# A change to a kernel

A Trainium2 kernel in Tile for eight cores. Each change is traced through the code before it is run; then its result is given, and at the end why.

## The inputs

From the reference program:

~~~python
D_MODEL = 1024
BATCH = 1
SEQ = 1024
DEPTH = 2
N_Q_A = 8
N_KV_A = 2
HEAD_DIM_A = 64
W_A = N_Q_A * HEAD_DIM_A
W_KV_A = N_KV_A * HEAD_DIM_A
WINDOW = 128
BLOCK = 128
N_HEADS_B = 4
HEAD_DIM_B = 128
W_B = N_HEADS_B * HEAD_DIM_B
N_HEADS_C = 4
DK_C = 128
DV_C = 256
WK_C = N_HEADS_C * DK_C
WV_C = N_HEADS_C * DV_C
GATE_RANK = 16
GATE_TEMP = 16.0
N_MEM = 256
N_HEADS_M = 4
HEAD_DIM_M = 128
W_M = N_HEADS_M * HEAD_DIM_M
CHUNK = 16
EPS = 1e-6
MASK_VALUE = -1e30
MIN_GATE = 1e-30
N_EVEN = (DEPTH + 1) // 2
N_ODD = DEPTH // 2
EVEN_SIZES = (W_A, W_KV_A, W_KV_A, W_A, W_B, W_B, W_B, W_B, W_B, W_M, W_M)
ODD_SIZES = (WK_C, WK_C, WV_C, WV_C, GATE_RANK, GATE_RANK, W_M, W_M)
EVEN_IN = sum(EVEN_SIZES)
ODD_IN = sum(ODD_SIZES)
MIX_EVEN = W_A + W_B + W_M
MIX_ODD = WV_C + W_M
kernel_name = "hybrid_bidir_swa_hgrn2_gla_mem"
_drawn_inputs = setup_float32
def setup_float32(seed: int = 0) -> dict:
    key = jax.random.key(0)
    ks = jax.random.split(key, 18)
    nrm = lambda k, shape, scale: jax.random.normal(k, shape, jnp.float32) * scale
    return {
        "x": nrm(ks[0], (BATCH, SEQ, D_MODEL), 1.0),
        "mem": nrm(ks[1], (BATCH, N_MEM, D_MODEL), 1.0),
        "norm_even": 1.0 + nrm(ks[2], (N_EVEN, D_MODEL), 0.02),
        "w_in_even": nrm(ks[3], (N_EVEN, D_MODEL, EVEN_IN), D_MODEL ** -0.5),
        "sink": nrm(ks[4], (N_EVEN, N_Q_A), 0.5),
        "lb_param": nrm(ks[5], (N_EVEN, 2, W_B), 0.5),
        "hgrn_norm": 1.0 + nrm(ks[6], (N_EVEN, W_B), 0.02),
        "w_out_even": nrm(ks[7], (N_EVEN, MIX_EVEN, D_MODEL), MIX_EVEN ** -0.5),
        "norm_odd": 1.0 + nrm(ks[8], (N_ODD, D_MODEL), 0.02),
        "w_in_odd": nrm(ks[9], (N_ODD, D_MODEL, ODD_IN), D_MODEL ** -0.5),
        "w_gate_up": nrm(ks[10], (N_ODD, 2, GATE_RANK, WK_C), GATE_RANK ** -0.5),
        "b_gate": nrm(ks[11], (N_ODD, 2, WK_C), 0.1),
        "gla_norm": 1.0 + nrm(ks[12], (N_ODD, WV_C), 0.02),
        "w_out_odd": nrm(ks[13], (N_ODD, MIX_ODD, D_MODEL), MIX_ODD ** -0.5),
        "mem_norm": 1.0 + nrm(ks[14], (D_MODEL,), 0.02),
        "w_mem_kv": nrm(ks[15], (DEPTH, D_MODEL, 2 * W_M), D_MODEL ** -0.5),
        "final_norm": 1.0 + nrm(ks[16], (D_MODEL,), 0.02),
    }
def setup_float32(seed=0):
    import zlib
    import numpy as np
    out = dict(_drawn_inputs(seed))
    spreads = {}
    factors = {'norm_even': 4.539,
     'sink': 8.0,
     'hgrn_norm': 6.768,
     'norm_odd': 3.461,
     'b_gate': 3.184,
     'gla_norm': 6.894,
     'mem_norm': 8.0,
     'final_norm': 2.858}
    for name, (base, spread) in spreads.items():
        noise = np.random.default_rng([zlib.crc32(name.encode()), seed]).standard_normal(out[name].shape)
        drawn = base * np.exp(spread * noise) if base else spread * noise
        out[name] = __import__('jax').numpy.asarray(drawn.astype(out[name].dtype))
    for name, factor in factors.items():
        out[name] = (out[name] * factor).astype(out[name].dtype)
    return out
def setup_inputs():
    return {k: jnp.asarray(v).astype(jnp.bfloat16) for k, v in setup_float32(0).items()}
~~~

## The kernel

This version passes the check below. Parts that the changes do not touch are left out, as marked.

~~~python
import numpy as np
from concourse import mybir, bass
from concourse.libnrt import (
    TRN2_NUM_CORES_PER_NODE,
    PhysicalAddress,
    get_dma_mask_from_physical,
    logical_to_physical_core_id,
)
from concourse.kernels.custom_comms.operand import DstId, remote_transfer
from concourse.kernels.custom_comms.mesh import tile_mesh_allgather_device
BF = mybir.dt.bfloat16
F32 = mybir.dt.float32
AF = mybir.ActivationFunctionType
ALU = mybir.AluOpType
AX = mybir.AxisListType
G8 = [list(range(8))]
NODE = TRN2_NUM_CORES_PER_NODE
NEG = -1e30
def input_shard_spec():
    return {}
def _phys(node_id_4):
    return [logical_to_physical_core_id(lg, node_id_4, trn_type="TRN2") for lg in range(NODE)]
# ... lines 23 to 25 left out
    for lg, ps in enumerate(phys_of):
        rank = lg % 8
        base = lg - rank
        tg = targets(rank)
# ... lines 30 to 43 left out
class Group:
    def __init__(self, tc, outs, n):
        self.tc, self.outs, self.n = tc, outs, n
        self.cm = tc.collective(replica_groups=G8, shared_outs=outs, sems=n + 1)
        self.cc = self.cm.__enter__()
        self.passed = self.cc.remote_sem_update_broadcast(self.cc.sems[n]).ins
    def send(self, i, targets, src_of, dst_of, engines=16, ns=None, wait=True):
        cc, tc = self.cc, self.tc
        same = _writes(0, targets, engines) == _writes(1, targets, engines)
        for arm in tc.SwitchCoreId([mybir.EngineType.Pool], n=NODE if same else 4 * NODE):
            rank, ws = _writes(arm.node_id_4 & 1, targets, engines)[arm.pa.phys]
            tr = []
            for t, pd, m in ws:
                pa = PhysicalAddress.from_phys(pd)
                tr.append(remote_transfer(
                    dst_ids=[DstId(rid=pa.rid, pnc=pa.pnc)], dma_engine_mask=m,
                    remote_sem=cc.sems[i].sem, src=src_of(rank, t), dst=dst_of(rank, t)))
            cc.remote_dma_fused(tr)
        if wait:
            self.wait(i, engines, ns)
    def wait(self, i, engines, ns=None):
        self.cc.wait_inc(self.cc.sems[i], engines, acquire=[self.outs[i]], expected_ns=ns)
    def gather(self, src, halves, dst_of, ns=None):
        cc, tc = self.cc, self.tc
        phys = [_phys(0), _phys(1)]
        for arm in tc.SwitchCoreId([mybir.EngineType.Pool], n=NODE if phys[0] == phys[1] else 4 * NODE):
# ... lines 70 to 72 left out
            if rank == 0:
                for i, n in ((0, 48), (1, 32), (2, 48)):
                    cc.wait_inc(cc.sems[i], n, acquire=[self.outs[i]], expected_ns=ns)
            else:
                ps, pd = pn[lg], pn[lg - rank]
# ... lines 78 to 80 left out
                for i, sl in [(0, halves[0]), (2, halves[1])] if rank < 4 else [(1, slice(None))]:
                    cc.remote_dma_fused([remote_transfer(
                        dst_ids=[DstId(rid=pa.rid, pnc=pa.pnc)], dma_engine_mask=m,
                        remote_sem=cc.sems[i].sem, src=src[:, sl], dst=dst_of(rank)[:, sl])])
    def close(self, ns=None):
        self.cc.wait_inc(self.cc.sems[self.n], self.passed.remote_sem_inc(), acquire=[self.outs[-1]], expected_ns=ns)
        self.cm.__exit__(None, None, None)
def p2p(tc, outs, targets, src_of, dst_of, engines=16, ns=None):
    g = Group(tc, outs, 1)
    g.send(0, targets, src_of, dst_of, engines, ns)
    g.close()
def _half(r):
    return [r - r % 4 + j for j in range(4)]
def _masks():
    s = np.arange(32)[:, None]
    t = np.arange(32)[None, :]
    out = []
    for l in range(5):
        par = (s >> (l + 1)) == (t >> (l + 1))
        sb, tb = (s >> l) & 1, (t >> l) & 1
        out.append(par & (sb == 0) & (tb == 1))
        out.append(par & (sb == 1) & (tb == 0))
    out += [s == t, np.zeros((32, 32), bool)]
    m = np.stack(out, 1).astype(np.float32)
    return np.tile(m, (4, 1, 1)).reshape(128, 12 * 32)
def kernel(tc, ins, outs):
# ... lines 107 to 111 left out
    DBG = globals().get("DBG")
    def dbg(name, ap):
        if DBG is not None:
            d = nc.dram_tensor("dbg_" + name, list(ap.shape), ap.dtype)
            nc.sync.dma_start(out=d.ap() if hasattr(d, "ap") and callable(d.ap) else d[:], in_=ap)
# ... lines 117 to 133 left out
    with tc.sbuf_pool(name="sb", bufs=1) as sb, tc.sbuf_pool(name="wk", bufs=2) as wk, \
            tc.psum_pool(name="ps", bufs=1) as pp:
        nct = [0]
        def T(shape, dt=BF, pool=sb, **k):
            nct[0] += 1
            return pool.tile(shape, dt, name=f"t{nct[0]}", **k)
        def big():
            return pp.tile([128, 512], F32, name="psbig", tag="big", bufs=4)
        def trp():
            return pp.tile([128, 8, 128], BF, name="pstr", tag="tr", bufs=2)
        dma = nc.sync.dma_start
        mm = nc.tensor.matmul
        V = nc.vector
        ACT = nc.scalar.activation
        P = nc.gpsimd
# ... lines 149 to 161 left out
        def wload(dst, src, off, n):
            dma(out=dst, in_=src[:, bass.ds(off, n)].rearrange("(k p) n -> p k n", p=128))
# ... lines 164 to 199 left out
        glb = T([128, 256])
# ... lines 201 to 230 left out
        def warm(n, cols=512):
            p = big()
            for _ in range(n):
                mm(p[:, 0:cols], lhsT=zt[:, 0:128], rhs=zt[:, 0:cols], start=True, stop=True)
        maskt = cb[:, 512:896].rearrange("p (l t) -> p l t", t=32)
        def rstd(ms, n, rmul=None):
            r = T([128, n], F32)
            v = T([128, n], F32)
            P.tensor_scalar(v[:], ms, 1e-6, None, op0=ALU.add)
            P.tensor_tensor(r[:], v[:], mhalf[:, 0:n], op=ALU.pow)
            if rmul is not None:
                V.tensor_tensor(r[:], r[:], rmul, op=ALU.mult)
            return r
# ... lines 244 to 249 left out
        ET = mybir.EngineType
# ... lines 251 to 258 left out
        def hilo_t(src):
            p = trp()
            for k in range(8):
                nc.tensor.transpose(p[:, k, :], src[:, k * 128:(k + 1) * 128], ident)
            return p
        def act_pr(p, go):
            pr = T([128, 8, 128], F32, wk, tag="pr")
            for k in range(8):
                ACT(pr[:, k], p[:, k], AF.Copy, scale=gcol[:, go + k:go + k + 1])
            return pr
        def hilo(p, go, hi, lo):
            pr = act_pr(p, go)
            ACT(hi, pr[:], AF.Copy)
            return lambda: P.tensor_tensor(lo, pr[:], hi, op=ALU.subtract)
        def sumsq(src, dst):
            junk = T([128, 1024], BF, wk, tag="junk", bufs=1)
            ACT(junk[:], src, AF.Square, scale=1.0 / 32, accum_out=dst)
        def xstat_a(b0, b1):
            V.tensor_scalar(vx[:, b0:b1], ssx[:, b0:b1], 1e-6, None, op0=ALU.add)
            P.tensor_tensor(rx[:, b0:b1], vx[:, b0:b1], mhalf[:, b0:b1], op=ALU.pow)
        def xstat_b(b0, b1):
            for b in range(b0, b1):
                V.tensor_scalar(diag[:, b], ident, rx[:, b:b + 1], None, op0=ALU.mult)
        g8 = gcol[:, 0:8].unsqueeze(2).to_broadcast([128, 8, 128])
        xps = []
        for b in range(4):
            p = trp() if b < 2 else pp.tile([128, 8, 128], BF, name="pstr2", tag="lv", bufs=2)
# ... lines 286 to 294 left out
        def lo_of(b, pr):
            bl = slice(b * 128, (b + 1) * 128)
            P.tensor_tensor(xL[:, :, bl], pr[:], xT[:, :, bl], op=ALU.subtract)
        def v_lo(b):
            pr = T([128, 8, 128], F32, wk, tag="pr")
            V.tensor_tensor(pr[:], xps[b][:], g8, op=ALU.mult)
            lo_of(b, pr)
# ... lines 302 to 304 left out
        def proj_g(pairs, m, n=512, every=2048):
            p = big()
            nl = len(pairs)
            c = 0
            for i, (w, rhs) in enumerate(pairs):
                for k in range(8):
                    mm(p[0:m, 0:n], lhsT=w(k), rhs=rhs(k), start=(i == 0 and k == 0), stop=(i == nl - 1 and k == 7))
                    c += n
                    if c >= every and not (i == nl - 1 and k == 7):
                        c = 0
                        yield
            return p
        def now(gen):
            while True:
                try:
                    next(gen)
                except StopIteration as e:
                    return e.value
        def proj(w, m, rhs, n=512):
            return now(proj_g([(w, rhs)], m, n))
        def rowbc(b0, n, rB):
            p = big()
            mm(p[:, 0:n * 128], lhsT=onesf[:], rhs=diag[:, b0:b0 + n].rearrange("p b t -> p (b t)"), start=True, stop=True)
            ACT(rB, p[:, 0:n * 128], AF.Copy)
        rB = T([128, 640], F32, sb, tag="rB")
        rh = T([128, 5], F32)
        def split(p, n, mul, rb, hi, lo):
            f = T([128, 512], F32, wk, tag="spl")
            V.scalar_tensor_tensor(f[:, 0:n], p[:, 0:n], mul, rb, op0=ALU.mult, op1=ALU.mult)
            ACT(hi, f[:, 0:n], AF.Copy)
            P.tensor_tensor(lo, f[:, 0:n], hi, op=ALU.subtract)
        class Filler:
            def __init__(self, fns):
                def chain():
                    for f in fns:
                        yield from f()
                        yield
                self.it = chain()
            def step(self, n):
                for _ in range(n):
                    if next(self.it, self) is self:
                        return
        class Scan:
            def __init__(self, qraw, Qs, Ks, fs, ksum, dv):
                self.qraw, self.Qs, self.Ks, self.tots, self.ksum, self.dv = qraw, Qs, Ks, fs, ksum, dv
                self.msk = T([128, 11, 4, 32], BF, wk, tag="msk", bufs=1)
                self.lv = {}
                self.pend = None
                self.split, self.kpool, self.late = False, False, []
                self.W = T([128, 2, 16], F32, wk, tag="Wend", bufs=1)
            def small(self, slot, K, Q):
                t = slot // 4
                if t not in self.lv:
                    self.lv[t] = pp.tile([128, 4, 4, 32], F32, name="lv", tag="lv", bufs=2)
                for c in range(4):
                    for b in range(4):
                        o = c * 128 + b * 32
                        mm(self.lv[t][32 * b:32 * b + 32, slot % 4, c, :], lhsT=K[:, o:o + 32], rhs=Q[:, o:o + 32], start=True, stop=True)
                if slot % 4 == 3 or slot == 10:
                    self.pend = (t, 4 if t < 2 else 3)
            def masks(self):
                if self.pend is not None:
                    t, n = self.pend
                    self.pend = None
                    src, eng = self.lv[t], V
                    if self.split and t < 2:
                        src, eng = T([128, 4, 4, 32], BF, wk, tag=f"PTa{t}", bufs=1), P
                        ACT(src[:], self.lv[t][:], AF.Copy)
                    go = lambda: eng.tensor_tensor(self.msk[:, 4 * t:4 * t + n], src[:, 0:n],
                                                   maskt[:, 4 * t:4 * t + n, :].unsqueeze(2).to_broadcast([128, n, 4, 32]), op=ALU.mult)
                    if self.split and t < 2:
                        self.late.append(go)
                    else:
                        go()
            def level(self, l, d):
                s = 1 << l
                n2 = 256 >> l
                K, Q, t = self.Ks[d], self.Qs[d], self.tots[d]
                if l < 5:
                    self.small(2 * l + d, K, Q)
                    if l == 4 and d == 1:
                        self.small(10, self.ksum, self.qraw)
                elif l < 7:
                    if l == 5 and d == 0:
                        self.abig = pp.tile([128, 4, 128], F32, name="abig", tag="lv", bufs=2)
                    abig = self.abig
                    w = 32 if l == 5 else 64
                    for c in range(4):
                        for e in range(0, 128, 2 * w):
                            se, te = (e, e + w) if d == 0 else (e + w, e)
                            mm(abig[se:se + w, c, te:te + w], lhsT=K[:, c * 128 + se:c * 128 + se + w],
                               rhs=Q[:, c * 128 + te:c * 128 + te + w], start=True, stop=True)
                if l == 7:
                    if d == 0:
                        self.p7 = big()
                    for j in range(2):
                        se, te = (2 * j, 2 * j + 1) if d == 0 else (2 * j + 1, 2 * j)
                        mm(self.p7[:, (2 * d + j) * 128:(2 * d + j + 1) * 128], lhsT=K[:, se * 128:se * 128 + 128],
                           rhs=Q[:, te * 128:te * 128 + 128], start=True, stop=True)
                if l == 7 and d == 1:
                    self.A7 = T([128, 4, 128], BF, wk, tag="A7", bufs=1)
                    ACT(self.A7[:].rearrange("p a b -> p (a b)"), self.p7[:], AF.Copy)
                tv = t[:].rearrange("p (n two) -> p n two", two=2)
                nt = T([128, n2], F32, wk, tag=f"tot{l}_{d}", bufs=1)
                (P if l < 4 else V).tensor_tensor(nt[:], tv[:, :, 0], tv[:, :, 1], op=ALU.mult)
                Kv = K[:].rearrange("p (n two s) -> p n two s", two=2, s=s)
                Qv = Q[:].rearrange("p (n two s) -> p n two s", two=2, s=s)
                ke, qe = (0, 1) if d == 0 else (1, 0)
                V.tensor_tensor(Kv[:, :, ke, :], Kv[:, :, ke, :], tv[:, :, 1 - ke].unsqueeze(2).to_broadcast([128, n2, s]), op=ALU.mult)
                V.tensor_tensor(Qv[:, :, qe, :], Qv[:, :, qe, :], tv[:, :, 1 - qe].unsqueeze(2).to_broadcast([128, n2, s]), op=ALU.mult)
                self.tots[d] = nt
            def end_state(self, Vv):
                dv, Ks, tots, W = self.dv, self.Ks, self.tots, self.W
                n = tots[0].shape[1]
                V.tensor_copy(W[:, 0, n - 1:n], tabt[:, 4:5])
                V.tensor_copy(W[:, 1, 0:1], tabt[:, 5:6])
                for j in range(n - 2, -1, -1) if n <= 4 else ():
                    V.tensor_tensor(W[:, 0, j:j + 1], W[:, 0, j + 1:j + 2], tots[0][:, j + 1:j + 2], op=ALU.mult)
                if n > 4:
                    V.tensor_tensor_scan(W[:, 0, n - 2::-1], tots[0][:, n - 1:0:-1], onesf[:, 0:n - 1], tabt[:, 4:5], ALU.mult, ALU.mult)
                V.tensor_tensor_scan(W[:, 1, 1:n], tots[1][:, 0:n - 1], onesf[:, 0:n - 1], tabt[:, 5:6], ALU.mult, ALU.mult)
                Kc = [T([128, 512], BF, wk, tag=f"Kc{d}", bufs=1) for d in range(2)]
                for d in range(2):
                    (P if d and self.kpool else V).tensor_tensor(Kc[d][:].rearrange("p (n s) -> p n s", n=n), Ks[d][:].rearrange("p (n s) -> p n s", n=n),
                                    W[:, d, 0:n].unsqueeze(2).to_broadcast([128, n, 512 // n]), op=ALU.mult)
                yield
                ptr = big()
                for d in range(2):
                    for c in range(4):
                        mm(ptr[:, c * 128:(c + 1) * 128], lhsT=Kc[d][:, c * 128:(c + 1) * 128], rhs=ident, start=(d == 0 and c == 0), stop=(d == 1 and c == 3))
                KT = T([128, 4, 128], BF, wk, tag="KT", bufs=1)
                ACT(KT[:].rearrange("p a b -> p (a b)"), ptr[:], AF.Copy)
                yield
                u = big()
                for c in range(4):
                    mm(u[:, 0:dv], lhsT=KT[:, c, :], rhs=Vv[:, c, :], start=(c == 0), stop=(c == 3))
                snd = T([128, dv], BF, sb, tag="snd")
                ACT(snd[:], u[:, 0:dv], AF.Copy)
                if not hasattr(self, "R"):
                    self.open_remote()
                self.grp.send(0, lambda r: [r ^ 4], lambda r, t: snd[:], lambda r, t: self.R[:], 8, 3000)
                self.grp.close()
            def open_remote(self):
                self.R = T([128, self.dv], BF, sb, tag="R")
                self.grp = Group(tc, [self.R[:]], 1)
            def finish_levels(self):
                Ks, Qs, tots = self.Ks, self.Qs, self.tots
                self.p8 = [big(), big()]
                for d in range(2):
                    for j in range(2):
                        s0, t0 = (j, 256) if d == 0 else (2 + j, 0)
                        mm(self.p8[d][:, j * 256:(j + 1) * 256], lhsT=Ks[d][:, s0 * 128:s0 * 128 + 128], rhs=Qs[d][:, t0:t0 + 256], start=True, stop=True)
                ab = T([128, 2], F32, wk, tag="ab")
                V.tensor_tensor(ab[:, 0:1], tots[0][:, 0:1], tabt[:, 6:7], op=ALU.mult)
                V.tensor_tensor(ab[:, 1:2], tots[1][:, 1:2], tabt[:, 7:8], op=ALU.mult)
                Qc = self.Qc = [T([128, 512], BF, wk, tag=f"Qc{d}", bufs=1) for d in range(2)]
                A7 = self.A7
                A8 = T([128, 8, 128], BF, wk, tag="A8", bufs=1)
                ACT(A8[:, 0:4].rearrange("p a b -> p (a b)"), self.p8[0][:], AF.Copy)
                V.tensor_copy(A8[:, 4:8].rearrange("p a b -> p (a b)"), self.p8[1][:])
                for d, sl, sc in ((0, slice(0, 256), tabt[:, 5:6]), (0, slice(256, 512), ab[:, 0:1]),
                                  (1, slice(0, 256), ab[:, 1:2]), (1, slice(256, 512), tabt[:, 4:5])):
                    V.tensor_scalar(Qc[d][:, sl], Qs[d][:, sl], sc, None, op0=ALU.mult)
                self.off = {(0, 1): A7[:, 0], (2, 3): A7[:, 1], (1, 0): A7[:, 2], (3, 2): A7[:, 3],
                            (0, 2): A8[:, 0], (0, 3): A8[:, 1], (1, 2): A8[:, 2], (1, 3): A8[:, 3],
                            (2, 0): A8[:, 4], (2, 1): A8[:, 5], (3, 0): A8[:, 6], (3, 1): A8[:, 7]}
            def assemble(self):
                abig, msk = self.abig, self.msk
                for sl in range(11):
                    for b in range(4):
                        mm(abig[32 * b:32 * b + 32, :, 32 * b:32 * b + 32], lhsT=ident[:, 32 * b:32 * b + 32],
                           rhs=msk[:, sl], start=(sl == 0), stop=(sl == 10))
                self.A = T([128, 4, 128], BF, wk, tag="Acomb", bufs=1)
                ACT(self.A[:], abig[:], AF.Copy)
            def out_local(self, Vv, nears=(True, False), chunks=(0, 1, 2, 3)):
                dv, per = self.dv, 512 // self.dv
                if nears[0]:
                    self.pt = [big() for _ in range(4 // per)]
                self.po = [self.pt[c // per][:, (c % per) * dv:(c % per + 1) * dv] for c in range(4)]
                for near in nears:
                    for c in chunks:
                        for s in range(4):
                            if (s // 2 == c // 2) == near:
                                mm(self.po[c], lhsT=self.A[:, c, :] if s == c else self.off[(s, c)], rhs=Vv[:, s, :],
                                   start=(near and s % 2 == 0 and c % per == 0), stop=False)
            def out_remote(self, gate_of, mix_of, rscale):
                self.out_remote_mm()
                self.out_remote_norm(gate_of, mix_of, rscale)
            def out_remote_mm(self, chunks=(0, 1, 2, 3)):
                per = 512 // self.dv
                for c in chunks:
                    for d in range(2):
                        mm(self.po[c], lhsT=self.Qc[d][:, c * 128:(c + 1) * 128], rhs=self.R[:], start=False, stop=(d == 1 and c % per == per - 1))
            def out_remote_norm(self, gate_of, mix_of, rscale):
                dv = self.dv
                ss = T([128, 4], F32, wk, tag="ss4")
                for c in range(4):
                    junk = T([128, dv], BF, wk, tag="junk2")
                    ACT(junk[:], self.po[c], AF.Square, scale=dv ** -0.5, accum_out=ss[:, c:c + 1])
                for c0 in (0, 2):
                    r = rstd(ss[:, c0:c0 + 2], 2, None if rscale is None else rscale[:, c0:c0 + 2])
                    for c in (c0, c0 + 1):
                        V.scalar_tensor_tensor(mix_of(c), self.po[c], r[:, c - c0:c - c0 + 1], gate_of(c), op0=ALU.mult, op1=ALU.mult)
        def pv(PTs, Vs, n, gate, mix):
            p = big()
            ni = len(PTs)
            pvw = p[:, 0:ni * n].rearrange("p (i d) -> p i d", i=ni)
            for i in range(ni):
                for j in range(len(PTs[i])):
                    mm(pvw[:, i], lhsT=PTs[i][j], rhs=Vs[i][j], start=(j == 0), stop=(j == len(PTs[i]) - 1))
            yield
            V.tensor_tensor(mix, p[:, 0:ni * n].rearrange("p (i d) -> p i d", i=4), gate, op=ALU.mult)
        class MemAttn:
            SC = 128.0 ** -0.5
            def __init__(self, qs, l):
                self.qs, self.l, self.vm = qs, l, Vm[l]
                self.den = T([128, 4], F32, wk, tag="denm")
                self.PT = [None] * 4
                self.gd = T([128, 4, 128], F32, wk, tag="gdm", bufs=1)
            def scores(self, i2):
                p = big()
                pairs = [(0, 0)] if len(self.qs) == 1 else [(0, 0), (0, 1), (1, 0)]
                for i in range(2):
                    q0 = (i2 * 2 + i) * 128
                    for n, (a, c) in enumerate(pairs):
                        mm(p[:, i * 256:(i + 1) * 256], lhsT=self.qs[a][:, q0:q0 + 128], rhs=KmT[self.l][c][:], start=(n == 0), stop=(n == len(pairs) - 1))
                yield
                mx = T([128, 2], F32, wk, tag="mxm")
                V.reduce_max(mx[:], p[:].rearrange("p (i k) -> p i k", i=2), axis=AX.X)
                nm = T([128, 2], F32, wk, tag="nmm")
                V.tensor_scalar(nm[:], mx[:], -self.SC, None, op0=ALU.mult)
                yield
                Pm = T([128, 2, 256], BF, wk, tag="Pm")
                for i in range(2):
                    ACT(Pm[:, i], p[:, i * 256:(i + 1) * 256], AF.Exp, scale=self.SC, bias=nm[:, i:i + 1], accum_out=self.den[:, i2 * 2 + i:i2 * 2 + i + 1])
                yield
                t = trp()
                for i in range(2):
                    for mb in range(2):
                        nc.tensor.transpose(t[:, i * 2 + mb, :], Pm[:, i, mb * 128:(mb + 1) * 128], ident)
                PT = T([128, 4, 128], BF, wk, tag="PTm")
                ACT(PT[:], t[:, 0:4], AF.Copy)
                for i in range(2):
                    self.PT[i2 * 2 + i] = [PT[:, i * 2], PT[:, i * 2 + 1]]
            def prep(self, rscale, gate):
                rr = T([128, 4], F32, wk, tag="rr")
                V.reciprocal(rr[:], self.den[:])
                if rscale is not None:
                    V.tensor_tensor(rr[:], rr[:], rscale, op=ALU.mult)
                V.tensor_tensor(self.gd[:], gate, rr[:].unsqueeze(2).to_broadcast([128, 4, 128]), op=ALU.mult)
            def finish(self, mix):
                yield from pv(self.PT, [[self.vm[:, 0], self.vm[:, 1]]] * 4, 128, self.gd[:], mix)
# ... lines 557 to 561 left out
        def zmm(d, h):
            sl = slice(h * 256, (h + 1) * 256)
            for k in range(8):
                mm(zp[d][:, sl], lhsT=wZ[:, k, d * 128:(d + 1) * 128], rhs=xT[:, k, sl], start=(k == 0), stop=(k == 7))
# ... lines 566 to 592 left out
        for d in range(2):
            Q = T([128, 512], BF, sb, tag=f"Q{d}")
# ... lines 595 to 615 left out
        def f_iB():
            for i2 in range(2):
                p = big()
                for i in (2 * i2, 2 * i2 + 1):
                    for k in range(8):
                        mm(p[:, (i % 2) * 128:(i % 2) * 128 + 128], lhsT=xT[:, k, i * 128:(i + 1) * 128], rhs=wV[:, k, 64:192], start=(k == 0), stop=(k == 7))
                yield
                for i in (2 * i2, 2 * i2 + 1):
                    ACT(V0[:, i], p[:, (i % 2) * 128:(i % 2) * 128 + 128], AF.Copy, scale=rh[:, i:i + 1])
        def f_halo_stat():
            xstat_b(4, 5)
            rowbc(4, 1, rB[:, 512:640])
            yield
        def f_bias():
            for e in range(2):
                b = T([128, 384])
                V.tensor_scalar(b[:], cb[:, 128:512], tabt[:, e:e + 1], None, op0=ALU.mult)
                ed = T([128, 2, 128])
                V.tensor_scalar(ed[:, 0], b[:, 0:128], tabt[:, 2:3], None, op0=ALU.add)
                V.tensor_scalar(ed[:, 1], b[:, 256:384], tabt[:, 3:4], None, op0=ALU.add)
                biasv.append((b, ed))
            V.tensor_copy(sk[:], sinkb[:])
            yield
        def two(c0):
            w = lambda k: wQ[:, k, c0:c0 + 128]
            return [(w, xr), (w, xl)]
        def f_qA():
            p = yield from proj_g(two(0), 128, 512, 1024)
            split(p, 512, 0.125, rB[:, 0:512], qAh, qAl)
        def f_kA():
            p = yield from proj_g(two(128), 128, 512, 1024)
            split(p, 512, 1.0, rB[:, 0:512], kAh[:, 128:640], kAl[:, 128:640])
        def f_kAh():
            w = lambda k: wQ[:, k, 128:256]
            p = yield from proj_g([(w, lambda k: xT[:, k, 512:640]), (w, lambda k: xL[:, k, 512:640])], 128, 128)
            split(p, 128, 1.0, rB[:, 512:640], kAh[:, 0:128], kAl[:, 0:128])
            P.tensor_copy(kAh[:, 640:768], kAh[:, 0:128])
            P.tensor_copy(kAl[:, 640:768], kAl[:, 0:128])
        def f_vA():
            p = big()
            for i in range(5):
                for k in range(8):
                    mm(p[:, i * 64:(i + 1) * 64], lhsT=xT[:, k, i * 128:(i + 1) * 128], rhs=wV[:, k, 0:64], start=(k == 0), stop=(k == 7))
                if i == 2:
                    yield
            yield
            for i in range(4):
                ACT(Va[:, i + 1], p[:, i * 64:(i + 1) * 64], AF.Copy, scale=rx[:, i:i + 1])
            ACT(Va[:, 0], p[:, 256:320], AF.Copy, scale=rx[:, 4:5])
            ACT(Va[:, 5], p[:, 256:320], AF.Copy, scale=rx[:, 4:5])
        def f_qM():
            p = yield from proj_g(two(256), 128)
            yield
            split(p, 512, 1.0, rB[:, 0:512], qMh[:], qMl)
        ssm = T([128, 2], F32)
        mlo = [None] * 2
        def mem_block(b):
            mlo[b] = hilo(hilo_t(memx[:, b]), 8, mT[:, :, b * 128:(b + 1) * 128], mL[:, :, b * 128:(b + 1) * 128])
        dgm = T([128, 2, 128], F32)
        def mem_stat_a():
            for b in range(2):
                sumsq(memx[:, b], ssm[:, b:b + 1])
        def mem_stat_p():
            v = T([128, 2], F32)
            P.tensor_scalar(v[:], ssm[:], 1e-6, None, op0=ALU.add)
            P.tensor_tensor(rm[:], v[:], mhalf[:, 0:2], op=ALU.pow)
        def mem_stat():
            for b in range(2):
                V.tensor_scalar(dgm[:, b], ident, rm[:, b:b + 1], None, op0=ALU.mult)
        def mem_bc():
            rmB = env["rmB"] = T([128, 256], F32)
            p = big()
            mm(p[:, 0:256], lhsT=onesf[:], rhs=dgm[:].rearrange("p b t -> p (b t)"), start=True, stop=True)
            ACT(rmB[:], p[:, 0:256], AF.Copy)
# ... lines 690 to 701 left out
        def f_vm(l):
            p = big()
            for mb in range(2):
                for k in range(8):
                    mm(p[:, mb * 128:mb * 128 + 128], lhsT=mT[:, k, mb * 128:(mb + 1) * 128], rhs=wvm[:, k, l, :], start=(k == 0), stop=(k == 7))
            yield
            for mb in range(2):
                ACT(Vm[l][:, mb], p[:, mb * 128:mb * 128 + 128], AF.Copy, scale=rm[:, mb:mb + 1])
        def gate_into(dst, p, scale):
            tg = T([128, 384], F32, wk, tag="tg")
            ACT(tg[:], p[:, 0:384], AF.Tanh, scale=scale)
            V.scalar_tensor_tensor(dst, tg[:], 1.0, p[:, 0:384], op0=ALU.add, op1=ALU.mult)
        def f_gate0(i):
            p = big()
            for k in range(8):
                mm(p[:, 0:384], lhsT=xT[:, k, i * 128:(i + 1) * 128], rhs=wG[:, k, :], start=(k == 0), stop=(k == 7))
                if k == 4:
                    yield
            yield
            gate_into(gate0[:, i], p, rh[:, i:i + 1])
        def f_gB():
            P.tensor_tensor(gB[:], gate0[:, :, 128:256], hgb[:].unsqueeze(1).to_broadcast([128, 4, 128]), op=ALU.mult)
            yield
# ... lines 725 to 727 left out
        PTA = [None] * 4
        def f_attn(i):
# ... lines 730 to 765 left out
            PT = T([128, 6, 128], BF, wk, tag=f"PTa{i}", bufs=1)
# ... lines 767 to 787 left out
        fm = Filler([f_qA, f_kA])
        es = Filler([lambda: S0.end_state(V0)])
        for slot in range(16):
# ... lines 791 to 808 left out
            if slot == 11:
                mem_block(0)
            if slot == 13:
                halo_lo()
            if slot == 14:
                S0.assemble()
        S0.finish_levels()
        rowbc(4, 1, rB[:, 512:640])
        fm.step(99)
        mem_bc()
        now(f_bias())
        now(f_kAh())
        now(f_vA())
        mlo[0]()
        wout1 = []
        def wout1_load(j, tg, after=None):
            w = T([128, 4, 1024], BF, sb, tag=tg)
            if after is not None:
                V.tensor_copy(w[0:1, 0, 0:1], after)
            dma(out=w[:], in_=ins["w_out_odd"][0, j * 512:(j + 1) * 512, :].rearrange("(k p) n -> p k n", p=128))
            wout1.append(w)
        wout1_load(0, "xb")
        wout1_load(1, "xL")
        class Exchange:
            def __init__(self, w, ktile, pieces):
                self.w, self.ktile, self.pieces, self.ps = w, ktile, pieces, None
                self.recv = [T([128, 4, len(qs) * 128], BF, sb, tag=f"recv{len(qs)}") for qs in pieces]
                self.grp = Group(tc, [t[:] for t in self.recv], len(pieces))
            def send(self, j, mix, ns, between=None):
                qs = self.pieces[j]
                nq = len(qs)
                recv = self.recv[j]
                snd = T([128, 4, nq * 128], BF, sb, tag=f"send{nq}")
                for h in range(2):
                    if between is not None and h:
                        between()
                    p = trp()
                    for i in (2 * h, 2 * h + 1):
                        for n, q in enumerate(qs):
                            nc.tensor.transpose(p[:, (i % 2) * nq + n, :], mix[:, i, q * 128:(q + 1) * 128], ident)
                    pw = p[:, 0:2 * nq].rearrange("p (i n) t -> p i (n t)", n=nq)
                    if h == 0:
                        ACT(snd[:, 0:2], pw, AF.Copy)
                    else:
                        V.tensor_copy(snd[:, 2:4], pw)
                self.go(j, snd, ns)
            def go(self, j, snd, ns):
                recv = self.recv[j]
                self.grp.send(j, _half, lambda r, t: snd[:, t % 4], lambda r, t: recv[:, r % 4], ns=ns)
            def project(self, j, last, ns=(0, 1)):
                recv, qs = self.recv[j], self.pieces[j]
                if self.ps is None:
                    self.ps = [pp.tile([128, 512], F32, name="pso", tag="lv", bufs=2) for _ in range(2)]
                for n in ns:
                    for c, (a, q) in enumerate(enumerate(qs)):
                        for r in range(4):
                            lm = mm(self.ps[n][:], lhsT=recv[:, r, a * 128:(a + 1) * 128], rhs=self.w(self.ktile(q, r))[:, n * 512:(n + 1) * 512],
                               start=(j == 0 and c == 0 and r == 0), stop=(last and c == len(qs) - 1 and r == 3))
                return lm
        def residual_norm(ps, mul, resid, xnew, gb, dst):
            ss = T([128, 2], F32, wk, tag="rss")
            xg = T([128, 512], F32, wk, tag="pr")
            sls = [slice(0, 512), slice(512, 1024)]
            for n, sl in enumerate(sls):
                res = V.scalar_tensor_tensor(xnew[:, sl], ps[n][:], mul, resid[:, sl], op0=ALU.mult, op1=ALU.add)
                junk = T([128, 512], BF, wk, tag="junk3")
                ACT(junk[:], xnew[:, sl], AF.Square, scale=1.0 / 32, accum_out=ss[:, n:n + 1])
            with tc.issue_after(res.ins):
                V.tensor_tensor(xg[:], xnew[:, sls[0]], gb[:, sls[0]], op=ALU.mult)
            v = T([128, 1], F32, wk, tag="nv")
            V.scalar_tensor_tensor(v[:], ss[:, 0:1], 1e-6, ss[:, 1:2], op0=ALU.add, op1=ALU.add)
            P.tensor_tensor(v[:], v[:], mhalf[:, 0:1], op=ALU.pow)
            ACT(dst[:, 0], xg[:], AF.Copy, scale=v[:, 0:1])
            V.scalar_tensor_tensor(dst[:, 1], xnew[:, sls[1]], v[:, 0:1], gb[:, sls[1]], op0=ALU.mult, op1=ALU.mult)
        A = [f_attn(i) for i in range(4)]
        gq = f_qM()
        M0[0] = MemAttn([qMh, qMl], 0)
        M0s = [M0[0].scores(i) for i in range(2)]
        def drain(g):
            for _ in g:
                pass
        def loc():
            S0.out_local(V0)
            S0.out_remote_mm()
        fo = f_attn_out()
        X = [[lambda: mem_block(1), lambda: mlo[1](), lambda: drain(gq)],
             [lambda: drain(f_gate0(0)), lambda: drain(f_km(0)), lambda: es.step(99)],
             [lambda: drain(f_gate0(1)), lambda: next(M0s[0]), lambda: drain(f_gate0(2)), lambda: next(M0s[0]), lambda: next(M0s[0])],
             [lambda: next(M0s[1]), lambda: next(M0s[1]), lambda: drain(f_gate0(3)), lambda: drain(f_gB()), lambda: next(fo),
              lambda: next(M0s[1]), loc]]
        for i in range(4):
            if i == 3:
                E0 = Exchange(lambda kt: wout0[:, kt], lambda q, r: q * 4 + r, [(0, 1), (2,)])
            next(A[i])
            next(A[i])
# ... lines 904 to 907 left out
        M0[0].prep(rx[:, 0:4], gate0[:, :, 256:384])
        S0.out_remote_norm(lambda c: gB[:, c], lambda c: mix0[:, c, 128:256], rx[:, 0:4])
        drain(A[3])
        now(f_vm(0))
        drain(M0s[0])
        next(fo)
# ... lines 914 to 960 left out
        ET = mybir.EngineType
# ... lines 962 to 968 left out
        pus = [pp.tile([128, 512], F32, name="pus", tag="lv", bufs=2) for _ in range(2)]
        def qk(h):
            for p, c0 in ((pk, 0), (pq, 128)):
                for k in range(4 * h, 4 * h + 4):
                    mm(p[:], lhsT=wZ1[:, k, c0:c0 + 128], rhs=hr(k), start=(k == 0), stop=(k == 7))
# ... lines 974 to 984 left out
        for d in range(2):
            ACT(ab[:, d], ab[:, d], AF.Exp, scale=-1.0 if d == 0 else 1.0, bias=0.0 if d == 0 else gcol[:, 17:18])
            ACT(ab[:, d], ab[:, d], AF.Ln, bias=1.0)
        V.scalar_tensor_tensor(ab[:, 0], pus[0][:], negb[:, 0:1], ab[:, 0], op0=ALU.min, op1=ALU.subtract)
        V.tensor_copy(Ks[0][:], pk[:])
        V.tensor_tensor(ab[:, 1], mn[:], ab[:, 1], op=ALU.subtract)
        for d in range(2):
            ACT(fs[d], ab[:, d], AF.Exp, scale=1.0 / 16.0, bias=negb[:, 2 + d:3 + d])
            V.scalar_tensor_tensor(Qs[d][:], pq[:], 128.0 ** -0.5, fs[d], op0=ALU.mult, op1=ALU.mult)
        ACT(Ks[1][:], pk[:], AF.Copy)
        ACT(ksum[:], pk[:], AF.Copy, scale=2.0)
        ACT(qraw[:], pq[:], AF.Copy, scale=128.0 ** -0.5)
        S1 = Scan(qraw, Qs, Ks, fs, ksum, 256)
        S1.split = S1.kpool = True
        V1 = T([128, 4, 256], BF, sb, tag="gdA")
        gate1 = T([128, 4, 256], BF, sb, tag="gate")
        gC = T([128, 4, 256], BF, sb, tag="rB")
        mix1 = T([128, 4, 256], BF, sb, tag="mix")
        qM1 = T([128, 512], BF, sb, tag="qM")
        def g_v(i2):
            p = big()
            for i in (2 * i2, 2 * i2 + 1):
                for k in range(8):
                    mm(p[:, (i % 2) * 256:(i % 2) * 256 + 256], lhsT=hk(i, k), rhs=wV1[:, k, :], start=(k == 0), stop=(k == 7))
                    if k == 3:
                        yield
                if i % 2 == 0:
                    yield
            ACT(V1[:, 2 * i2:2 * i2 + 2].rearrange("p i d -> p (i d)"), p[:], AF.Copy)
        def g_q():
            p = big()
            for k in range(8):
                mm(p[:], lhsT=wZ1[:, k, 288:416], rhs=hr(k), start=(k == 0), stop=(k == 7))
                if k % 2 and k < 7:
                    yield
            ACT(qM1[:], p[:], AF.Copy)
        def g_gate(i2):
            p = big()
            for i in (2 * i2, 2 * i2 + 1):
                for k in range(8):
                    mm(p[:, (i % 2) * 256:(i % 2) * 256 + 256], lhsT=hk(i, k), rhs=wG1[:, k, 0:256], start=(k == 0), stop=(k == 7))
                    if k == 3:
                        yield
                if i % 2 == 0:
                    yield
            ACT(gate1[:, 2 * i2:2 * i2 + 2].rearrange("p i d -> p (i d)"), p[:], AF.Silu)
            for i in (2 * i2, 2 * i2 + 1) if i2 else ():
                P.tensor_tensor(gC[:, i], gate1[:, i], glb[:], op=ALU.mult)
        SC = 128.0 ** -0.5
        denm = T([128, 4], F32, wk, tag="denm")
        rrm = T([128, 4], F32, wk, tag="rr")
        PTm = [None] * 2
        gMT = T([128, 512], F32, wk, tag="gdm", bufs=1)
        msnd = T([128, 4, 128], BF, sb, tag="send1")
        class Mem:
            def __init__(self):
                self.p, self.P, self.Pn, self.nm = [None] * 2, [None] * 2, [None] * 2, [None] * 2
            def scores(self, i2):
                p = self.p[i2] = big()
                for i in range(2):
                    q0 = (i2 * 2 + i) * 128
                    mm(p[:, i * 256:(i + 1) * 256], lhsT=qM1[:, q0:q0 + 128], rhs=KmT[1][0][:], start=True, stop=True)
            def softmax_v(self, i2):
                p = self.p[i2]
                mx = T([128, 2], F32, wk, tag="mxm")
                V.reduce_max(mx[:], p[:].rearrange("p (i k) -> p i k", i=2), axis=AX.X)
                nm = self.nm[i2] = T([128, 2], F32, wk, tag="nmm")
                V.tensor_scalar(nm[:], mx[:], -SC, None, op0=ALU.mult)
            def softmax_a(self, i2):
                p, nm = self.p[i2], self.nm[i2]
                Pm = self.P[i2] = T([128, 2, 256], F32, wk, tag="spl")
                for i in range(2):
                    ACT(Pm[:, i], p[:, i * 256:(i + 1) * 256], AF.Exp, scale=SC, bias=nm[:, i:i + 1], accum_out=denm[:, i2 * 2 + i:i2 * 2 + i + 1])
            def normalise(self, i2):
                sl = slice(2 * i2, 2 * i2 + 2)
                V.reciprocal(rrm[:, sl], denm[:, sl])
                Pn = self.Pn[i2] = T([128, 2, 256], BF, wk, tag="Pm")
                for i in range(2):
                    V.tensor_scalar(Pn[:, i], self.P[i2][:, i], rrm[:, 2 * i2 + i:2 * i2 + i + 1], 0.5, op0=ALU.mult, op1=ALU.mult)
            def transposes(self, i2):
                t = trp()
                for i in range(2):
                    for mb in range(2):
                        nc.tensor.transpose(t[:, mb * 2 + i, :], self.Pn[i2][:, i, mb * 128:(mb + 1) * 128], ident)
                PTm[i2] = T([128, 4, 128], BF, wk, tag="PTm")
                ACT(PTm[i2][:], t[:, 0:4], AF.Copy)
            def gate_mm(self):
                p = self.pg = big()
                for k in range(8):
                    mm(p[:], lhsT=wG1[:, k, 256:384], rhs=hr(k), start=(k == 0), stop=(k == 7))
            def gate_tanh(self):
                self.tg = T([128, 512], F32, wk, tag="spl")
                ACT(self.tg[:], self.pg[:], AF.Tanh, scale=0.5)
            def gate(self):
                V.scalar_tensor_tensor(gMT[:], self.tg[:], 1.0, self.pg[:], op0=ALU.add, op1=ALU.mult)
            def out_mm(self):
                p = self.po = big()
                for i2 in range(2):
                    for mb in range(2):
                        mm(p[:, i2 * 256:(i2 + 1) * 256], lhsT=Vm[1][:, mb], rhs=PTm[i2][:, 2 * mb:2 * mb + 2].rearrange("p i t -> p (i t)"), start=(mb == 0), stop=(mb == 1))
            def out(self):
                V.tensor_tensor(msnd[:].rearrange("p i t -> p (i t)"), self.po[:], gMT[:], op=ALU.mult)
        M = Mem()
        fm = Filler([lambda: g_v(0), lambda: g_v(1), lambda: g_gate(0), lambda: g_gate(1)])
        es = Filler([lambda: S1.end_state(V1)])
        fm.step(3)
        for slot in range(16):
            S1.masks()
            S1.level(slot // 2, slot % 2)
            if slot == 8:
                S1.open_remote()
            if slot in (9, 11, 12):
                es.step(1)
            if slot == 9:
                for go in S1.late:
                    go()
                for i in (0, 1):
                    P.tensor_tensor(gC[:, i], gate1[:, i], glb[:], op=ALU.mult)
            if slot < 15:
                fm.step(1)
            if slot == 14:
                S1.assemble()
        S1.finish_levels()
        S1.out_local(V1, (True,))
        E1 = Exchange(lambda kt: wout1[kt // 4][:, kt % 4], lambda q, r: (2 * r + q) if q < 2 else 8 + r, [(0, 1), (2,)])
        nc.scalar.preload_act_table_set("exp_and_others")
        for cs in ((0, 1), (2, 3)):
            S1.out_local(V1, (False,), cs)
            S1.out_remote_mm(cs)
        S1.out_remote_norm(lambda c: gC[:, c], lambda c: mix1[:, c], None)
        now(g_q())
        M.scores(0)
        M.softmax_v(0)
        def between():
            M.scores(1)
        E1.send(0, mix1, 3000, between)
        M.softmax_v(1)
        M.softmax_a(0)
        M.softmax_a(1)
        M.gate_mm()
        M.gate_tanh()
        for i2 in range(2):
            M.normalise(i2)
            M.transposes(i2)
        M.gate()
        E1.project(0, False, (0,))
        M.out_mm()
        M.out()
        E1.go(1, msnd, 3000)
        E1.project(0, False, (1,))
        E1.grp.close()
        E1.project(1, True)
        man.__exit__(None, None, None)
        x3 = T([128, 1024], F32, sb, tag="fp")
        yo = T([128, 2, 512], BF, sb, tag="memx")
        residual_norm(E1.ps, 1.0, x2, x3, fnb, yo)
        hv = [slice(0, 512), slice(512, 1024)]
        G2 = Group(tc, [allo[:, 1:4, hv[0]], allo[:, 4:8], allo[:, 1:4, hv[1]]], 3)
        yf = yo[:].rearrange("p n f -> p (n f)")
        G2.gather(yf, hv, lambda q: allo[:, q], ns=3500)
        dma(out=out[0, 0:128, :], in_=yf)
        for q0, q1, sl in ((1, 4, hv[0]), (4, 8, slice(0, 1024)), (1, 4, hv[1])):
            dma(out=out[0, q0 * 128:q1 * 128, sl].rearrange("(r p) f -> p r f", p=128), in_=allo[:, q0:q1, sl])
        G2.close()
~~~

## The check

Each version is built for the chip and then run in the instruction-level simulator with its race detector on. The run must end, and the outputs must be finite and agree with the reference within bounds. A version can fail by a data race, a semaphore race, a deadlock, NaN or inf, wrong values, a read of memory that it has not written, or a refusal by the build. The simulator fills memory that was never written with NaN and refuses most reads of bytes that still belong to an earlier tile. Tile gives a tile its slot at its first write; tiles of one tag take their slots in the order in which the code first writes them, while other ready work may be reordered; a deadlock over slots is found when the kernel is built.

## Change 1, to the kernel above

~~~diff
--- before.py
+++ after.py
@@ -447,13 +447,15 @@
             def open_remote(self):
                 self.R = T([128, self.dv], BF, sb, tag="R")
                 self.grp = Group(tc, [self.R[:]], 1)
-            def finish_levels(self):
+            def finish_levels(self, between=None):
                 Ks, Qs, tots = self.Ks, self.Qs, self.tots
                 self.p8 = [big(), big()]
                 for d in range(2):
                     for j in range(2):
                         s0, t0 = (j, 256) if d == 0 else (2 + j, 0)
                         mm(self.p8[d][:, j * 256:(j + 1) * 256], lhsT=Ks[d][:, s0 * 128:s0 * 128 + 128], rhs=Qs[d][:, t0:t0 + 256], start=True, stop=True)
+                    if between is not None:
+                        between()
                 ab = T([128, 2], F32, wk, tag="ab")
                 V.tensor_tensor(ab[:, 0:1], tots[0][:, 0:1], tabt[:, 6:7], op=ALU.mult)
                 V.tensor_tensor(ab[:, 1:2], tots[1][:, 1:2], tabt[:, 7:8], op=ALU.mult)
@@ -852,18 +854,19 @@
                     else:
                         V.tensor_copy(snd[:, 2:4], pw)
                 self.go(j, snd, ns)
-            def go(self, j, snd, ns):
+            def go(self, j, snd, ns, wait=True):
                 recv = self.recv[j]
-                self.grp.send(j, _half, lambda r, t: snd[:, t % 4], lambda r, t: recv[:, r % 4], ns=ns)
+                self.grp.send(j, _half, lambda r, t: snd[:, t % 4], lambda r, t: recv[:, r % 4], ns=ns, wait=wait)
             def project(self, j, last, ns=(0, 1)):
                 recv, qs = self.recv[j], self.pieces[j]
-                if self.ps is None:
+                first = self.ps is None
+                if first:
                     self.ps = [pp.tile([128, 512], F32, name="pso", tag="lv", bufs=2) for _ in range(2)]
                 for n in ns:
                     for c, (a, q) in enumerate(enumerate(qs)):
                         for r in range(4):
                             lm = mm(self.ps[n][:], lhsT=recv[:, r, a * 128:(a + 1) * 128], rhs=self.w(self.ktile(q, r))[:, n * 512:(n + 1) * 512],
-                               start=(j == 0 and c == 0 and r == 0), stop=(last and c == len(qs) - 1 and r == 3))
+                               start=(first and c == 0 and r == 0), stop=(last and c == len(qs) - 1 and r == 3))
                 return lm
         def residual_norm(ps, mul, resid, xnew, gb, dst):
             ss = T([128, 2], F32, wk, tag="rss")
@@ -1028,7 +1031,7 @@
                 if i % 2 == 0:
                     yield
             ACT(gate1[:, 2 * i2:2 * i2 + 2].rearrange("p i d -> p (i d)"), p[:], AF.Silu)
-            for i in (2 * i2, 2 * i2 + 1) if i2 else ():
+            for i in (2 * i2, 2 * i2 + 1):
                 P.tensor_tensor(gC[:, i], gate1[:, i], glb[:], op=ALU.mult)
         SC = 128.0 ** -0.5
         denm = T([128, 4], F32, wk, tag="denm")
@@ -1055,12 +1058,12 @@
                 Pm = self.P[i2] = T([128, 2, 256], F32, wk, tag="spl")
                 for i in range(2):
                     ACT(Pm[:, i], p[:, i * 256:(i + 1) * 256], AF.Exp, scale=SC, bias=nm[:, i:i + 1], accum_out=denm[:, i2 * 2 + i:i2 * 2 + i + 1])
-            def normalise(self, i2):
-                sl = slice(2 * i2, 2 * i2 + 2)
-                V.reciprocal(rrm[:, sl], denm[:, sl])
-                Pn = self.Pn[i2] = T([128, 2, 256], BF, wk, tag="Pm")
-                for i in range(2):
-                    V.tensor_scalar(Pn[:, i], self.P[i2][:, i], rrm[:, 2 * i2 + i:2 * i2 + i + 1], 0.5, op0=ALU.mult, op1=ALU.mult)
+            def normalise(self):
+                V.reciprocal(rrm[:], denm[:])
+                for i2 in range(2):
+                    Pn = self.Pn[i2] = T([128, 2, 256], BF, wk, tag="Pm")
+                    for i in range(2):
+                        P.tensor_scalar(Pn[:, i], self.P[i2][:, i], rrm[:, 2 * i2 + i:2 * i2 + i + 1], None, op0=ALU.mult)
             def transposes(self, i2):
                 t = trp()
                 for i in range(2):
@@ -1069,14 +1072,12 @@
                 PTm[i2] = T([128, 4, 128], BF, wk, tag="PTm")
                 ACT(PTm[i2][:], t[:, 0:4], AF.Copy)
             def gate_mm(self):
-                p = self.pg = big()
+                p = big()
                 for k in range(8):
                     mm(p[:], lhsT=wG1[:, k, 256:384], rhs=hr(k), start=(k == 0), stop=(k == 7))
-            def gate_tanh(self):
-                self.tg = T([128, 512], F32, wk, tag="spl")
-                ACT(self.tg[:], self.pg[:], AF.Tanh, scale=0.5)
-            def gate(self):
-                V.scalar_tensor_tensor(gMT[:], self.tg[:], 1.0, self.pg[:], op0=ALU.add, op1=ALU.mult)
+                    if k % 2 and k < 7:
+                        yield
+                ACT(gMT[:], p[:], AF.Silu)
             def out_mm(self):
                 p = self.po = big()
                 for i2 in range(2):
@@ -1085,9 +1086,10 @@
             def out(self):
                 V.tensor_tensor(msnd[:].rearrange("p i t -> p (i t)"), self.po[:], gMT[:], op=ALU.mult)
         M = Mem()
-        fm = Filler([lambda: g_v(0), lambda: g_v(1), lambda: g_gate(0), lambda: g_gate(1)])
+        fm = Filler([g_q, lambda: g_v(0), lambda: g_v(1), lambda: g_gate(0), lambda: g_gate(1)])
+        gm = Filler([M.gate_mm])
         es = Filler([lambda: S1.end_state(V1)])
-        fm.step(3)
+        fm.step(4)
         for slot in range(16):
             S1.masks()
             S1.level(slot // 2, slot % 2)
@@ -1098,42 +1100,34 @@
             if slot == 9:
                 for go in S1.late:
                     go()
-                for i in (0, 1):
-                    P.tensor_tensor(gC[:, i], gate1[:, i], glb[:], op=ALU.mult)
-            if slot < 15:
-                fm.step(1)
+            if slot in (2, 3):
+                M.scores(slot - 2)
+            if slot in (3, 4):
+                M.softmax_v(slot - 3)
+                M.softmax_a(slot - 3)
+            if slot == 6:
+                M.normalise()
+            if slot in (12, 13):
+                M.transposes(slot - 12)
+            fm.step(1)
             if slot == 14:
                 S1.assemble()
-        S1.finish_levels()
+        S1.finish_levels(lambda: gm.step(1))
         S1.out_local(V1, (True,))
         E1 = Exchange(lambda kt: wout1[kt // 4][:, kt % 4], lambda q, r: (2 * r + q) if q < 2 else 8 + r, [(0, 1), (2,)])
-        nc.scalar.preload_act_table_set("exp_and_others")
         for cs in ((0, 1), (2, 3)):
             S1.out_local(V1, (False,), cs)
             S1.out_remote_mm(cs)
         S1.out_remote_norm(lambda c: gC[:, c], lambda c: mix1[:, c], None)
-        now(g_q())
-        M.scores(0)
-        M.softmax_v(0)
-        def between():
-            M.scores(1)
-        E1.send(0, mix1, 3000, between)
-        M.softmax_v(1)
-        M.softmax_a(0)
-        M.softmax_a(1)
-        M.gate_mm()
-        M.gate_tanh()
-        for i2 in range(2):
-            M.normalise(i2)
-            M.transposes(i2)
-        M.gate()
-        E1.project(0, False, (0,))
+        gm.step(99)
         M.out_mm()
         M.out()
-        E1.go(1, msnd, 3000)
-        E1.project(0, False, (1,))
+        E1.go(1, msnd, 3000, False)
+        E1.send(0, mix1, 3000)
+        E1.grp.wait(1, 16, 3000)
+        E1.project(1, False)
         E1.grp.close()
-        E1.project(1, True)
+        E1.project(0, True)
         man.__exit__(None, None, None)
         x3 = T([128, 1024], F32, sb, tag="fp")
         yo = T([128, 2, 512], BF, sb, tag="memx")
~~~

### Trace

1. Hunks in diff order.
 a. `finish_levels` gains `between`, called after each `d` pair of `p8` matmuls (tag `big`, 4 banks).
 b. `go` passes `wait` to `Group.send`.
 c. `project` opens its accumulation by `first` instead of `j == 0` (two `pso` tiles, tag `lv`).
 d. `g_gate` writes `gC` for both halves; the slot 9 copy is removed.
 e. `normalise` handles all four columns of `denm`, scales on `P` and drops 0.5.
 f. `gate_mm` becomes a generator ending in a Silu into `gMT`; `gate_tanh` and `gate` are gone.
 g. `g_q` leads `fm`, `gm` is new, and `fm.step(4)` precedes the loop.
 h. Scores, softmax, normalise and transposes move into slots 2, 3, 4, 6, 12, 13.
 i. The tail sends piece 1 first, waits later, projects 1 then 0; the activation-table preload is gone.

2. Hunk a with f: which banks of `big` are live? Write order is `p8[0]` (d=0), the gate's `p` (k=0,1), `p8[1]` (d=1), then k=2,3 of the gate. That is three. `out_local` has `per = 512 // 256 = 2`, so two `pt` tiles follow. `pt[0]` takes the fourth bank and `pt[1]` can take that of `p8[0]`, whose only reader is `ACT(A8[:, 0:4]...)`, written earlier and dependent on no later matmul. `M.out_mm` takes the sixth tile, after `gm.step(99)`; `p8[1]` is free through `V.tensor_copy(A8[:, 4:8]...)`, and the gate's bank is released by its own Silu. No wait points forward in this chain. The interleaved groups sit in different banks, so a `start=True` of `p8[1]` clears no bits of the gate. The Trainium skill limits that clear to the bank containing the output.

3. Does the gate finish? First `next`: k=0,1. Second: k=2,3. `step(99)`: k=4,5, then k=6,7 with `stop` at 7 and `ACT(gMT[:], p[:], AF.Silu)`. `M.out` reads `gMT` afterwards. Closed by `gm.step(99)`.

4. Hunk g: `g_q` yields at k=1,3,5, and `chain` yields once more after it. Four steps therefore run k=0..7 and `ACT(qM1[:], p[:], AF.Copy)`. Each `g_v` or `g_gate` yields at k=3 and the end of its even i, at k=3 of its odd i, and through `chain`: four steps. Slots 0-3 run `g_v(0)`, 4-7 `g_v(1)`, 8-11 `g_gate(0)`, 12-15 `g_gate(1)`. The third part of `end_state` reads `V1` at slot 12; it is complete at slot 7. The guard `slot < 15` is gone, so slot 15 runs the last `g_gate(1)` step, and `gC` is whole before `out_remote_norm`.

5. Hunk h: slot 2 runs `M.scores(0)`, reading `qM1` (written before the loop) and `KmT[1][0]` from the memory part. Slot 3 runs scores(1), `softmax_v(0)`, `softmax_a(0)`. Slot 4 runs the half-1 softmax. Slot 6 normalises: `denm` columns 0:2 and 2:4 are all written by `accum_out`. Slots 12 and 13 transpose `Pn[0]` and `Pn[1]`. Every read follows its write in the text.

6. `big` in the loop: slot 3 holds scores 0, scores 1 and the filler tile of `g_v(0)`, three. At slot 4 the filler opens `g_v(1)` after both softmax halves have been written. At slot 11 there are `g_gate(0)` and `ptr`; at 12 `u` and `g_gate(1)`; at 14-15 `p7` and `g_gate(1)`. Never above four.

7. Other tags: `spl` has 2 slots for two `Pm` tiles held from slot 3 to slot 6, and no printed line takes a third between. Tag `Pm` has two `Pn` tiles for 2 slots; `PTm` two for 2; `mxm` and `nmm` two each. `tr` has two banks, and the two loop transposes use one each, read by `ACT(PTm[i2][:], t[:, 0:4], AF.Copy)`.

8. Tag `qM` (bufs=1) is now written before the loop rather than after it. Could an earlier holder of `qM` still be read in the loop, such as `qraw` or `ksum` at slot 9? Then the first write of `qM1` would wait for a read that comes behind a matmul depending on it. The allocations of `qraw` and `ksum` are in left-out lines; the printed lines show no such sharing. This remains an open risk, and the same applies to holders of `spl` and `Pm`.

9. Hunk e on GpSimd: `P.tensor_scalar(Pn[:, i], self.P[i2][:, i], rrm[...], None, op0=ALU.mult)`. The input is fp32 `spl` in SBUF, the scalar is fp32 [128,1] in SBUF, the output is bf16 in SBUF. No PSUM operand, which is the Trainium skill's prohibition for GpSimd. Inside the method `P` is the outer `nc.gpsimd`; `self.P` is the list. `V.reciprocal` writes all four `rrm` columns first, and Tile supplies the cross-engine wait.

10. Is the arithmetic equal? Before: (tanh(x/2)+1)·x times 0.5 on the probabilities, which is x·sigmoid(x). Now: Silu(x) with factor 1. Equal up to rounding. Silu already runs on `gate1`, so the function itself is in use. Removing `preload_act_table_set` alters no printed operand; the Trainium skill says the compiler back end places a load before an activation that needs one.

11. Hunk d: with `else ()` removed, i2=0 multiplies `gC[:, 0:2]` after the Silu at slot 11; the removed slot 9 loop did that before. Each chunk is written once. Both inputs, `gate1[:, i]` and `glb[:]`, precede it.

12. Tail: `E1.go(1, msnd, 3000, False)` fuses sends into `recv[1]` on `sems[1]`. `E1.send(0, ...)` sends and waits on `sems[0]`. Then `E1.grp.wait(1, 16, 3000)` waits for 16 on `sems[1]` and acquires `outs[1]`, which is `recv[1]`. The two counts are separate semaphores, so neither wait can be met by the other's increments. Each core issues both sends before either wait, so no circular wait forms. `msnd` (tag `send1`) is not rewritten while its send is in flight. `_writes` is partly left out; its count of 16 is the default both sends already used.

13. `E1.project(1, False)`: `first` is True, c=0 only, r=0..3. For n=0 and n=1 the r=0 matmul has `start=True`, no stop. It reads `wout1[2]` by `ktile = 8 + r`, and `recv[1]` after its acquire. Then `close` acquires `outs[-1]`, again `recv[1]`, after those reads: an ordering edge only. `G2` shows the same shape with its output DMAs before `close`. `project(0, True)`: `first` is False, so c=0..1, r=0..3 add, and c=1, r=3 stops. `recv[0]` was acquired in `send(0)`. All 12 k-tiles are summed once.

14. The `first` test changes `E0` also. If `E0` called `project(0, False, (0,))` and then `(1,)`, the second bank would get no `start`. Those calls are left out. With the default `ns=(0, 1)`, j=0 first sets both banks' start exactly as before.

15. Tag `lv` for `pso`: two banks, whose last loop holders are `lv[2]` and `abig`. `assemble` at slot 14 consumes `msk` and copies `abig` by ACT, well before the projection. No extra `lv` tile was added.

16. Weighing: every printed access closes. The riskiest new access is the early `recv[1]` read, closed by `E1.grp.wait(1, 16, 3000)`. Residual risks are unseen holders of `qM` (a slot cycle) and an unseen split `E0` projection (wrong values). The forecast is a pass.

Verdict before the run: it passes the check (chance of passing: 80 in 100).

### Result

The version passed the check.

## Why change 1 passed

A near version read memory that it had not written, or went out of bounds:

~~~text
concourse.bass_interp.WorkerFailure: Worker process crashed during simulation: 1 (exit code 1), 2 (exit code 1), 4 (exit code 1), 5 (exit code 1), 6 (exit code 1), 7 (exit code 1), 8 (exit code 1)
Worker 1 raised RuntimeError: Attempt to read data for sbuf tensor t198_4176 (id: 203) accessed memory that's potentially conflicting with
- t69_397 (line 139, id: 74)
(The other workers' errors are in this exception's `raised`, and on stderr.)
~~~

From that version to this one:

~~~diff
--- before.py
+++ after.py
@@ -855,7 +855,7 @@
                         V.tensor_copy(snd[:, 2:4], pw)
                 self.go(j, snd, ns)
-            def go(self, j, snd, ns):
+            def go(self, j, snd, ns, wait=True):
                 recv = self.recv[j]
-                self.grp.send(j, _half, lambda r, t: snd[:, t % 4], lambda r, t: recv[:, r % 4], ns=ns)
+                self.grp.send(j, _half, lambda r, t: snd[:, t % 4], lambda r, t: recv[:, r % 4], ns=ns, wait=wait)
             def project(self, j, last, ns=(0, 1)):
                 recv, qs = self.recv[j], self.pieces[j]
@@ -1032,5 +1032,5 @@
                     yield
             ACT(gate1[:, 2 * i2:2 * i2 + 2].rearrange("p i d -> p (i d)"), p[:], AF.Silu)
-            for i in (2 * i2, 2 * i2 + 1) if i2 else ():
+            for i in (2 * i2, 2 * i2 + 1):
                 P.tensor_tensor(gC[:, i], gate1[:, i], glb[:], op=ALU.mult)
         SC = 128.0 ** -0.5
@@ -1101,6 +1101,4 @@
                 for go in S1.late:
                     go()
-                for i in (0, 1):
-                    P.tensor_tensor(gC[:, i], gate1[:, i], glb[:], op=ALU.mult)
             if slot in (2, 3):
                 M.scores(slot - 2)
@@ -1125,6 +1123,7 @@
         M.out_mm()
         M.out()
-        E1.go(1, msnd, 3000)
+        E1.go(1, msnd, 3000, False)
         E1.send(0, mix1, 3000)
+        E1.grp.wait(1, 16, 3000)
         E1.project(1, False)
         E1.grp.close()
~~~

The change puts `g_q` ahead of the gate work in `fm`, which moves the Silu that writes `gate1`. `g_q` and each `g_v` or `g_gate` take four filler steps. In the passing kernel, `fm.step(3)` plus one step per slot puts the Silu of `g_gate(0)` in step 12, which is slot 8, so the slot 9 loop read `gate1[:, 0]` and `gate1[:, 1]` after their write. With `g_q` in front and `fm.step(4)`, that Silu is step 16, in slot 11.

The line that keeps this right is `for i in (2 * i2, 2 * i2 + 1):`, directly after the Silu in `g_gate`. Each read of `gate1` now follows its own write, wherever the filler puts it.

The near version kept `if i2 else ()` and the slot 9 loop. There `P.tensor_tensor(gC[:, i], gate1[:, i], glb[:], op=ALU.mult)` came two slots before the first write of `gate1`. The message reports a read of `t198_4176` over bytes of `t69_397`. The read tile must be `gate1`: the other lines that differ only move where the wait on `recv[1]` is declared, which holds no engine, and `recv[1]` is read after that declaration in both versions. `t69_397` is then an earlier holder of those bytes, perhaps `gate0` under the same tag `gate`; its allocation is left out. The rule is the checker's, as stated under "The check" and shown in the message: most reads of bytes that still belong to an earlier tile are refused.

On a chip. No chip run of this version is shown, and a pass in the simulator leaves that open.

The trace in hindsight. The forecast was right, and step 11 decided it: it puts the Silu at slot 11 and both inputs before the multiply. It did not say why slot 9 had been safe: Silu at slot 8 there. The recount agrees with step 4: 4 + 16 filler steps serve five generators of four.

Step 12 is false in "waits for 16 on `sems[1]`" and "sends and waits on `sems[0]`". Here `wait_inc` only declares the count; later accesses to the acquired buffer wait, and the engine is not held by the declaration.

Steps 8 and 14 rested on left-out lines (holders of `qM`, `spl` and `Pm`; the `E0` calls). The pass settles them for this build and simulator run: no slot cycle and no missing start showed.

To carry over. When work is put at the front of a filler that is stepped once per slot, recount the step at which each later generator writes its tile and compare it with every read pinned to a fixed slot number; a read placed directly after the write in the generator moves with it.
